# A change to a kernel

A Trainium2 kernel in raw Bass. Each change is traced through the code before it is run; then its result is given, and at the end why.

## The inputs

From the reference program:

~~~python
D_MODEL = 1024
BATCH = 1
SEQ = 512
DEPTH = 2
GRID_W = 64
CTX_LEN = 256
NORM_EPS = 1e-6
ROPE_BASE = 10000.0
N_MOD = 6
MLA_HEADS = 8
MLA_Q_LORA = 384
MLA_KV_LORA = 256
MLA_NOPE = 64
MLA_ROPE = 32
MLA_V = 64
MLA_WIDTH = MLA_HEADS * MLA_V
MLA_SCALE = (MLA_NOPE + MLA_ROPE) ** -0.5
ATTN_Q_BLOCK = 128
POOL_WINDOWS = (2, 4, 8, 16)
POOL_GROUPS = 4
POOL_GROUP_DIM = 128
POOL_WIDTH = POOL_GROUPS * POOL_GROUP_DIM
SWA_Q_HEADS = 8
SWA_KV_HEADS = 2
SWA_HEAD_DIM = 64
SWA_WINDOW = 128
SWA_BLOCK = 128
SWA_WIDTH = SWA_Q_HEADS * SWA_HEAD_DIM
SWA_SCALE = SWA_HEAD_DIM ** -0.5
N_BRANCHES = 3
IN_SPLITS = (MLA_Q_LORA, MLA_KV_LORA, MLA_ROPE, POOL_WIDTH, SWA_Q_HEADS * SWA_HEAD_DIM, SWA_KV_HEADS * SWA_HEAD_DIM, SWA_KV_HEADS * SWA_HEAD_DIM, N_BRANCHES * D_MODEL)
IN_OFFSETS = tuple(sum(IN_SPLITS[:j]) for j in range(len(IN_SPLITS) + 1))
IN_WIDTH = IN_OFFSETS[-1]
N_EXPERTS = 64
TOP_K = 8
N_GROUPS = 8
TOPK_GROUPS = 4
D_EXPERT = 256
D_SHARED = 256
~~~

The reference program's inputs, by name, type and shape:

~~~text
x: float32 [1, 512, 1024]
c: float32 [1, 1024]
ctx: float32 [1, 256, 1024]
c_ctx: float32 [1024]
w_mod: float32 [2, 1024, 6144]
b_mod: float32 [2, 6144]
g_mix: float32 [2, 1024]
g_ffn: float32 [2, 1024]
w_in: float32 [2, 1024, 5024]
g_mla_q: float32 [2, 384]
g_mla_kv: float32 [2, 256]
w_mla_uq: float32 [2, 384, 768]
w_mla_ukv: float32 [2, 256, 1024]
w_pool: float32 [2, 4, 128, 128]
pool_scale: float32 [2, 512]
swa_sink: float32 [2, 8]
w_br_mla: float32 [2, 512, 1024]
w_br_pool: float32 [2, 512, 1024]
w_br_swa: float32 [2, 512, 1024]
w_out: float32 [2, 1024, 1024]
w_router: float32 [2, 1024, 64]
router_bias: float32 [2, 64]
w_exp_gate: float32 [2, 64, 1024, 256]
w_exp_up: float32 [2, 64, 1024, 256]
w_exp_down: float32 [2, 64, 256, 1024]
w_sh_gate: float32 [2, 1024, 256]
w_sh_up: float32 [2, 1024, 256]
w_sh_down: float32 [2, 256, 1024]
g_final: float32 [1024]
~~~

## The kernel

This version passes the check below. Parts that the changes do not touch are left out, as marked.

~~~python
from contextlib import ExitStack
import concourse.bass as bass
from concourse import mybir
F32, F32R, BF16, I32 = mybir.dt.float32, mybir.dt.float32r, mybir.dt.bfloat16, mybir.dt.int32
ALU, ACT, AX = mybir.AluOpType, mybir.ActivationFunctionType, mybir.AxisListType
P = 128
D, DEPTH, SEQ, CTX = 1024, 2, 512, 256
DK = D // P
TOK = CTX + SEQ
NT, CT = TOK // P, CTX // P
EPS = 1e-6
QL, KVL, ROPE, POOLW, SWQ, SWKV = 384, 256, 32, 512, 512, 128
# ... lines 13 to 18 left out
E, DE, TOPK, GROUPS, KEEP = 64, 256, 8, 8, 4
# ... lines 20 to 24 left out
TABN = 120
UNROLL = 4
DEPTH_W = 4
LISTN = E * MAXB
HROW = D + E
RING, SLOT = 3, 4096
NVEC = 73
V_B, V_GM, V_GF, V_PS, V_GQ, V_GKV = 0, 48, 56, 64, 68, 71
# ... lines 33 to 40 left out
def active(l):
    return list(range(NT)) if l < DEPTH - 1 else list(range(CT, NT))
def max_blocks(l):
    return (len(active(l)) * P * TOPK + E * (P - 1)) // P
def max_turns(l):
    return -(-max_blocks(l) // UNROLL) * UNROLL
class Job:
# ... lines 48 to 55 stand in the diff
    if br == "m":
        return NT if t >= CT else CT
    return CT if t < CT else min(NT - 1, t + 1) - max(CT, t - 1) + 1 + CT
def make_plan():
# ... lines 60 to 66 stand in the diff
            counts["act"] += 1
            job.count = counts["act"]
        act_jobs.append(job)
    def add(kind, *args, drain=None, panel=None, buf=None, held=None):
        if drain is None:
            jobs.append(Job(kind, args, None, None, None, None, None))
            act_jobs.append(jobs[-1])
# ... lines 74 to 82 stand in the diff
        if held is None:
            in_turn(job)
        else:
            held.append(job)
        last[buf] = job
        jobs.append(job)
        names[(kind,) + args] = job
        for p in (panel if isinstance(panel, list) else [panel] if panel else []):
            if not panels or all(q[0] != p for q in panels):
                panels.append([p, job])
            for q in panels:
                if q[0] == p:
                    q[1] = job
    def modulation(l, p, *between):
        add("modr", l, p, drain="act", panel=("mod", l, p))
        for kind, args, kw in between:
            add(kind, *args, **kw)
        add("mod", l, p, drain="dve", panel=("mod", l, p))
# ... lines 101 to 107 left out
    def attention(l, br):
        items = [(t, h) for t in active(l) for h in range(HEADS)]
        stacked = [("stack", l)] if br == "s" else None
        def scores(i, held=None):
            if i < len(items):
                add("S", l, br, i, drain="act" if br == "m" else "dve", panel=stacked, buf=f"slot{i % 2}", held=held)
# ... lines 114 to 116 left out
        for p in range(len(items) // 2 + 2):
            modulated = rest.pop(0) if l == 0 and p in {"m": (2, 4, 6, 8), "s": (8,)}[br] and rest else None
            if modulated:
                add("modr", *modulated, drain="act", panel=("mod",) + modulated, buf="T")
# ... lines 121 to 123 left out
            for i in (2 * p, 2 * p + 1):
                if i < len(items):
                    for u in range(len(turned_units(key_count(l, br, items[i][0])))):
                        add("T", l, br, i, u, drain="dve" if i % 2 else "act", buf="T")
# ... lines 128 to 130 left out
            for t in late:
                add("yT", l, br, t, drain="dve", buf="T")
            late = []
            if modulated:
                add("mod", *modulated, drain="dve", panel=("mod",) + modulated, buf="T")
            if 1 <= p <= len(items) // 2:
                add("PV", l, br, 2 * p - 2, drain="dve", buf="O")
# ... lines 138 to 146 left out
    for l in range(DEPTH):
        A = active(l)
        for k in range(DK):
            add("h", l, k, drain=alt[k % 2])
        for c in range(2):
            add("ckv", l, c, drain="act", panel=("ckv", l))
        add("kr", l, drain="act", panel=("ckv", l))
        more_modulation(("rk", (l,), dict(drain="dve")))
        add("krp", l, drain="dve")
        for c in range(3):
            add("cq", l, c, drain="act", panel=("cq", l))
        more_modulation(("rq", (l,), dict(drain="dve")))
        for j in range(4):
            add("kn", l, j, drain=alt[j % 2], panel=("ukv", l))
        for t in range(NT):
            add("v", l, t, drain=alt[t % 2], panel=("ukv", l))
        more_modulation()
        for j in range(2):
            add("qr", l, j, drain="act", panel=("uq", l))
            add("qrp", l, j, drain="dve")
        for j in range(4):
            add("qn", l, j, drain=alt[j % 2], panel=("uq", l))
        attention(l, "m")
        add("ks", l, drain="act", panel=("ks", l))
        add("vs", l, drain="act", panel=("ks", l))
        add("ksp", l, drain="dve")
        for c in range(4):
            add("qs", l, c, drain="act", panel=[("qs", l), ("qs_high", l)])
            if c:
                add("qsp", l, c - 1, drain="dve")
        add("u", l, 0, drain="act", panel=("u", l))
        add("qsp", l, 3, drain="dve")
        for c in range(1, 4):
            add("u", l, c, drain="act", panel=("u", l))
        attention(l, "s")
        for g in range(4):
            add("pm", l, g, drain="dve", panel=("pm", l))
        for b in range(3):
            for n2 in range(DK // 2):
                jobs4 = [(k, (l, n2, b, c), dict(drain=e, panel=("merge", l, n2, b)))
# ... lines 187 to 192 left out
        assert not rest
        streams = (0, 1) if l < DEPTH - 1 else (0,)
# ... lines 195 to 219 stand in the diff
        add("tail", l)
    return jobs, act_jobs, names, panels
def build(nc, x, c, ctx, c_ctx, w_mod, b_mod, g_mix, g_ffn, w_in, g_mla_q, g_mla_kv, w_mla_uq, w_mla_ukv, w_pool,
          pool_scale, swa_sink, w_br_mla, w_br_pool, w_br_swa, w_out, w_router, router_bias, w_exp_gate, w_exp_up,
# ... lines 224 to 227 left out
    LISTS = [nc.dram_tensor(f"slot_list{l}", [P * LISTN, 1], I32, kind="Internal").ap() for l in range(DEPTH)]
# ... lines 229 to 231 left out
    with ExitStack() as stack:
        def sb(name, n, dt=F32, rows=P):
            return stack.enter_context(nc.sbuf_tensor(name, [rows, n], dt))
        def sem(name):
            return stack.enter_context(nc.semaphore(name))
# ... lines 237 to 245 left out
        VY = region("region_v", 6144)
        C = region("region_c", 4608)
        ring = region("ring", RING * SLOT)
# ... lines 249 to 275 left out
        tab = sb("tab", 2 * TABN + 8, I32, 1)
# ... lines 277 to 332 left out
        fb = C[:, 0:2048].rearrange("p (a n) -> p a n", a=2)
        junk = C[:, 2048:3072]
# ... lines 335 to 340 stand in the diff
        slots = C[:, 3200:3200 + LISTN].bitcast(I32)
        s1_shared = C[:, 3584:4096].rearrange("p (a n) -> p a n", a=2)
# ... lines 343 to 346 left out
        WSL = [K, VY, ring[:, 0:6144], ring[:, 6144:12288]]
        wgu = [w[:, 0:4096].rearrange("p (g k n) -> p g k n", g=2, k=DK) for w in WSL]
        WSL_r = [K_r, VY_r, ring_r[:, 0:6144], ring_r[:, 6144:12288]]
        wgu_lo = [w[:, 0:4096].rearrange("p (g k n) -> p g k n", g=2, k=DK) for w in WSL_r]
        wgu_hi = [v.rearrange("p (g k n) -> p g k n", g=2, k=2) for v in (
# ... lines 352 to 354 left out
        PS = stack.enter_context(nc.psum_tensor("ps", [P, 4096], F32))
        slot = {name: PS[:, 512 * at:512 * (at + n)] for name, (at, n) in BANKS.items()}
# ... lines 357 to 359 left out
        s_con, s_vec, s_mask = sem("s_con"), sem("s_vec"), sem("s_mask")
        s_vecs = [sem(f"s_vecs{l}") for l in range(DEPTH)]
        s_panel = [sem(f"s_panel{i}") for i in range(RING)]
        filled = sem("filled")
        drained = {"act": sem("drained_act"), "dve": sem("drained_dve")}
        s_x, s_xs, s_xr = sem("s_x"), sem("s_xs"), sem("s_xr")
        s_csm, s_css = sem("s_csm"), sem("s_css")
        ssq_ready, var_ready, rstd_ready, xn_ready = sem("ssq_ready"), sem("var_ready"), sem("rstd_ready"), sem("xn_ready")
        pre_ssq, pre_var, pre_rstd, summed = sem("pre_ssq"), sem("pre_var"), sem("pre_rstd"), sem("summed")
        rms_rec, rms_sqrt, cn_ready = sem("rms_rec"), sem("rms_sqrt"), sem("cn_ready")
        roped, rope_copied = sem("roped"), sem("rope_copied")
        max_ready, exp_ready, rden_ready = sem("max_ready"), sem("exp_ready"), sem("rden_ready")
        sink_sum, sink_exp = sem("sink_sum"), sem("sink_exp")
        h_high, h_low, w_high, w_low = sem("h_high"), sem("h_low"), sem("w_high"), sem("w_low")
        y_high, y_low = sem("y_high"), sem("y_low")
        piece_high, piece_low = sem("piece_high"), sem("piece_low")
        q_stacked, k_stacked = [sem("q_high"), sem("q_low")], [sem("k_high"), sem("k_low")]
        u_zero, pooled = sem("u_zero"), sem("pooled")
        x_new, f_ready, s_h = sem("x_new"), sem("f_ready"), [sem("s_h0"), sem("s_h1")]
        w_ready, s_w = sem("w_ready"), [sem("s_w0"), sem("s_w1")]
        sh_silu, sh_ready, s_sh = sem("sh_silu"), sem("sh_ready"), [sem("s_sh0"), sem("s_sh1")]
        setup_dve, s_zero, tab_ready = sem("setup_dve"), sem("s_zero"), sem("tab_ready")
        s_turns = sem("s_turns")
# ... lines 383 to 388 stand in the diff
                                             "gu_part", "w_hi", "w_lo", "tr_done", "hT_done", "dn_done", "silu_done", "h_ready",
                                             "xgT_a", "xgT_b", "hT_ev", "y_a", "y_b", "gat0", "gat1", "gat2", "gat3",
                                             "scat0", "scat1", "listed", "list_in", "slots_ready", "in_ready", "out_ready")}
             for l in range(DEPTH)]
        s_choice, s_empty, placed = sem("s_choice"), sem("s_empty"), sem("placed")
        chain = {e: [sem(f"chain_{e}"), 0] for e in ("act", "dve", "pool")}
# ... lines 395 to 398 left out
        def after(eng, *name):
            j = names[name]
            eng.wait_ge(drained[j.drain], j.count)
# ... lines 402 to 421 left out
        def turning_done(eng, l, br, i):
            eng.wait_ge(filled, names["T", l, br, i, len(units(l, br, i)) - 1].fill)
# ... lines 424 to 489 left out
        def _(sp):
            sp.dma_start(con[:], consts).then_inc(s_con, 16)
            sp.dma_start(choices[:], choice).then_inc(s_choice, 16)
# ... lines 493 to 504 left out
            def kpn(w, a, b):
                return w[:, a:b].rearrange("(k p) n -> p k n", p=P)
            def panel_parts(key):
# ... lines 508 to 531 left out
                if kind == "merge":
                    n, b = key[2], key[3]
                    g0 = OFF_G + b * D + 256 * n
                    br = (w_br_mla, w_br_pool, w_br_swa)[b]
# ... lines 536 to 543 stand in the diff
            def load_panel(n):
                key, _ = panels[n]
                if n >= RING:
                    sp.wait_ge(filled, panels[n - RING][1].fill)
                for at, ks, src in panel_parts(key):
                    w = src.shape[2]
                    dst = ring[:, SLOT * (n % RING) + at:SLOT * (n % RING) + at + ks * w]
# ... lines 551 to 561 left out
            for l in range(DEPTH):
                sp.dma_start(LISTS[l].rearrange("(p n) a -> p (n a)", p=P), nobody).then_inc(s_empty, 16)
            for l in range(DEPTH):
                A = active(l)
# ... lines 566 to 568 left out
                sp.wait_ge(filled, names["yT", l, "m", NT - 1].fill)
                sp.dma_start(cs_s, rope_swa).then_inc(s_css, 16)
                load_until(("wo", l, 1))
                sp.wait_ge(filled, names["b", l, 3, 2, 1].fill)
                if l == 0:
                    sp.dma_start(XT[:, 0:CT, :], ctx[0].rearrange("(t p) d -> p t d", p=P)).then_inc(s_xr, 16)
# ... lines 575 to 588 stand in the diff
                    for g, w in enumerate((w_exp_gate, w_exp_up)):
                        sp.dma_start(wgu[s][:, g, :, :].rearrange("p k n -> p (k n)"),
                                     w[l][bass.ds(e, 1), :, :].rearrange("e (p k) n -> (e p) (k n)", p=P))\
                            .then_inc(sl[f"wgu{s}"], 16)
# ... lines 593 to 596 left out
                def expert(n):
                    return sp.value_load(tab[0:1, bass.ds(n, 1)], min_val=0, max_val=E - 1)
# ... lines 599 to 607 stand in the diff
                    load_gate_up(expert(n), n)
                    load_down(expert(n), n)
                with sp.Fori(0, max_turns(l) // UNROLL) as m:
                    with sp.If(UNROLL * m < n_blocks):
                        for r in range(UNROLL):
                            n = UNROLL * m + r
                            with sp.If(n + DEPTH_W < n_blocks):
                                e = expert(n + DEPTH_W)
                                sp.wait_ge(sl["gu_part"], 4 * (n + 1))
# ... lines 617 to 636 left out
        def _(pe):
            mm = nc.tensor.matmul
            def panel(key):
                at = loaded(pe, key)
                return ring[:, at:at + SLOT]
            def chunks(buf, k, w):
                return buf[:, 0:k * w].rearrange("p (k n) -> p k n", k=k)
# ... lines 644 to 671 left out
            def moe(l):
# ... lines 673 to 679 left out
                def gate_up(w, n):
# ... lines 681 to 683 left out
                    for c in range(4):
# ... lines 685 to 691 left out
                        last.then_inc(sl["gu_part"], 1)
# ... lines 693 to 700 left out
                with pe.Fori(0, max_turns(l) // UNROLL) as m:
                    with pe.If(UNROLL * m < n_blocks):
                        for r in range(UNROLL):
                            n, s, w, before = UNROLL * m + r + 1, (r + 1) % 2, (r + 1) % UNROLL, r
# ... lines 705 to 708 left out
                            with pe.If(n <= n_blocks):
                                pe.wait_ge(sl[f"wdn{before}"], 16 * (m + 1))
# ... lines 711 to 722 left out
            for job in jobs:
                kind, a = job.kind, job.args
                if job.drain:
                    ps = slot[job.slot]
                    for before in job.before:
                        pe.wait_ge(drained[before.drain], before.count)
# ... lines 729 to 868 left out
                elif kind in ("g", "b"):
                    l, n2, b, cc = a
                    buf = panel(("merge", l, n2, b))
# ... lines 872 to 903 left out
                elif kind == "o":
                    l, t = a
                    for half in range(2):
                        w = chunks(panel(("wo", l, half)), DK, 512)
                        if t == active(l)[0]:
# ... lines 909 to 912 left out
                elif kind == "f":
                    l, t = a
                    n = active(l).index(t)
                    pe.wait_ge(f_ready, n + 1 + (NT if l else 0))
# ... lines 917 to 923 stand in the diff
                elif kind == "sg":
                    l, t = a
                    w = panel(("shgu", l)).rearrange("p (g k n) -> p g k n", g=2, k=DK)
                    for k in range(DK):
                        last = mm(ps[:, 0:512], hT[:, k, t * P:t * P + P], w[:, :, k, :], start=k == 0, stop=k == DK - 1)
                elif kind == "sT":
                    l, t = a
                    after(pe, "sg", l, t)
                    n = active(l).index(t)
# ... lines 933 to 942 left out
                elif kind == "pos":
                    l, t = a
                    A = active(l)
                    pe.wait_ge(w_ready, A.index(t) + 1 + (NT if l else 0))
# ... lines 947 to 960 left out
                elif kind == "moe":
                    for before in fills[-3:]:
                        pe.wait_ge(drained[before.drain], before.count)
# ... lines 964 to 966 left out
                if job.drain:
                    last.then_inc(filled, 1)
        @block.scalar
        def _(act):
            A_ = nc.scalar.activation
            def copy(o, i):
                return A_(o, i, ACT.Copy)
            def copy_scaled(o, i, factor):
                return A_(o, i, ACT.Copy, scale=factor)
            def moe(l):
                sl = L[l]
                act.wait_ge(tab_ready, l + 1)
                n_blocks = act.value_load(tab[0:1, 2 * TABN:2 * TABN + 1], min_val=1, max_val=max_blocks(l))
                def tokens(s, count):
                    act.wait_ge(sl["tr_done"], count)
                    copy(xT_hi[s], m_tr.rearrange("p (k s) -> p k s", k=DK)).then_inc(sl["xgT_a"], 1)
# ... lines 983 to 996 stand in the diff
                tokens(1, 2)
                with act.Fori(0, max_turns(l) // UNROLL) as m:
                    with act.If(UNROLL * m < n_blocks):
                        for r in range(UNROLL):
                            n, s = UNROLL * m + r + 1, (r + 1) % 2
                            with act.If(n + 1 < n_blocks):
                                weights_of((r + 2) % UNROLL, m + (r + 2) // UNROLL + 1, n)
# ... lines 1004 to 1007 left out
                            with act.If(n <= n_blocks):
                                act.wait_ge(sl["dn_done"], n)
                                act.wait_ge(sl[f"scat{1 - s}"], 16 * (UNROLL // 2 * m + r // 2 + 1))
                                copy(yb[:, 1 - s, 0:512], m_y[:, 0:512]).then_inc(sl["y_a"], 1)
            def weights_high(l, i):
                at = loaded(act, gate_key(l, i))
                if i == 0:
                    act.wait_ge(filled, names["yT", l, "s", NT - 1].fill)
# ... lines 1016 to 1020 left out
            for job in act_jobs:
                kind, a, ps = job.kind, job.args, slot[job.slot] if job.drain else None
# ... lines 1023 to 1034 left out
                if mine:
                    act.wait_ge(filled, job.fill)
# ... lines 1037 to 1115 left out
                elif kind == "qsp":
# ... lines 1117 to 1121 left out
                    if a[1] == 3:
                        act.wait_ge(filled, panels[panel_no["stack", l] - RING][1].fill)
                        for kv in range(2):
                            for r in (64 * kv, 64 - 64 * kv):
                                copy(keys2(l)[r:r + 64, 0, kv, :], KS[64 * kv:64 * kv + 64, :]).then_inc(k_stacked[0], 1)
# ... lines 1127 to 1134 left out
                elif kind == "g":
# ... lines 1136 to 1139 left out
                    A_(sview(SG[:, i % 2, :], ev), pview(ps, ev), ACT.Sigmoid).then_inc(drained["act"], 1)
                    if a[1] == a[3] == 0 and a[2]:
# ... lines 1142 to 1144 left out
                        for k in range(4):
                            copy(y_hi[a[2]][:, k, t0:TOK], (Ym, Yp, Ys)[a[2]][:, k, t0:TOK]).then_inc(y_high, 1)
# ... lines 1147 to 1157 left out
                elif kind == "f":
                    last = copy(hT[:, :, a[1] * P:a[1] * P + P], ps.rearrange("p (k n) -> p k n", k=DK))
                elif kind == "r":
                    last = A_(scores[:, a[1] * E:a[1] * E + E], ps[:, 0:E], ACT.Sigmoid)
                elif kind == "sg":
                    n = active(l).index(a[1])
                    act.wait_ge(filled, job.fill)
                    A_(s1_shared[:, n % 2, :], ps[:, 0:DE], ACT.Silu).then_inc(sh_silu, 1)
# ... lines 1166 to 1171 stand in the diff
                        act.wait_ge(s_sh[n % 2], store_no(l, n) - 16)
                    last = copy(yb[:, n % 2, :], ps)
# ... lines 1174 to 1176 left out
                elif kind == "tail":
                    if l < DEPTH - 1:
# ... lines 1179 to 1197 left out
                if last is not None:
                    last.then_inc(drained["act"], 1)
                if kind == "S" and a[1] == "m" and a[2] in HALF:
                    k = HALF.index(a[2])
                    copy(h_hi[:, k, :], hT[:, k, :]).then_inc(h_high, 1)
                for i in split_now(kind, a) if kind != "qsp" else ():
                    key, at, high = split_piece(l, i)
                    loaded(act, key)
                    if i == 4:
                        act.wait_ge(filled, panels[panel_no["qs_high", l] - RING][1].fill)
                    elif i == 12:
                        act.wait_ge(filled, names["yT", l, "m", NT - 1].fill)
                    copy(high, ring[:, at:at + 512]).then_inc(piece_high, 1)
        @block.vector
        def _(dve):
            vec = nc.vector
            tt, ts, stt = vec.tensor_tensor, vec.tensor_scalar, vec.scalar_tensor_tensor
# ... lines 1215 to 1235 left out
            def route(l, t):
                sc = scores[:, t * E:t * E + E]
                sel, t1, t2, t3 = (rt[:, i * E:i * E + E] for i in range(4))
                n = active(l).index(t)
                g8 = t1.rearrange("p (g j) -> p g j", g=GROUPS)
                gs, rank, pen, v8 = (rsm[:, 8 * i:8 * i + 8] for i in range(4))
                total, inv = rsm[:, 32:33], rsm[:, 33:34]
                after(dve, "r", l, t)
                link(tt(sel, sc, bias[:, l * E:l * E + E], ALU.add))
                for g in range(GROUPS):
                    ins = vec.max(g8[:, g, :], sel[:, 8 * g:8 * g + 8])
                link(ins)
                link(tt(gs, g8[:, :, 0], g8[:, :, 1], ALU.add))
                gj = gs.unsqueeze(1).broadcast_to([P, GROUPS, GROUPS])
                gi = gs.unsqueeze(2).broadcast_to([P, GROUPS, GROUPS])
                v2, v3 = (v.rearrange("p (g j) -> p g j", g=GROUPS) for v in (t2, t3))
                tt(v2, gj, gi, ALU.is_gt)
                link(tt(v3, gj, gi, ALU.is_equal))
                link(tt(t3, t3, cst("lower"), ALU.mult))
                link(tt(t2, t2, t3, ALU.add))
                link(vec.tensor_reduce(rank, v2, AX.X, ALU.add))
                link(ts(rank, rank, float(KEEP), None, ALU.is_lt))
                link(ts(pen, rank, -NEG, NEG, ALU.mult, ALU.add))
                vs_ = sel.rearrange("p (g j) -> p g j", g=GROUPS)
                link(tt(vs_, vs_, rank.unsqueeze(2).broadcast_to([P, GROUPS, 8]), ALU.mult))
                link(tt(vs_, vs_, pen.unsqueeze(2).broadcast_to([P, GROUPS, 8]), ALU.add))
                link(vec.max(v8, sel))
                link(vec.match_replace(t1, v8, sel, -3e38))
                link(tt(t2, t1, sel, ALU.not_equal))
                vec.tensor_copy(Mb[:, t * E:t * E + E], t2)
                link(tt(t3, sc, t2, ALU.mult))
                link(vec.tensor_reduce(total, t3, AX.X, ALU.add))
                link(vec.reciprocal(inv, total))
                if n >= 2:
                    dve.wait_ge(s_w[n % 2], store_no(l, n) - 16)
                ts(Wt[:, n % 2, :], t3, inv, ROUTED, ALU.mult, ALU.mult).then_inc(w_ready, 1)
            def place_tokens(l, t, ps):
# ... lines 1273 to 1280 left out
                vec.tensor_reduce(b, past, AX.X, ALU.add).then_inc(drained["dve"], 1)
                dve.wait_ge(drained["dve"], names["pos", l, t].count)
# ... lines 1283 to 1287 left out
                ts(place[:, 8 * n:8 * n + 8], best[:], -1.0, None, ALU.add).then_inc(placed, 1)
            def moe(l):
# ... lines 1290 to 1294 left out
                def weights_of(w, n):
                    for c in range(4):
                        dve.wait_ge(sl["w_hi"], 4 * n + c + 1)
                        tt(wgu_lo[w][:, :, 2 * c:2 * c + 2, :], wgu[w][:, :, 2 * c:2 * c + 2, :], wgu_hi[c],
                           ALU.subtract).then_inc(sl["w_lo"], 1)
                def hidden(s, w, n):
                    e = dve.value_load(tab[0:1, bass.ds(n, 1)], min_val=0, max_val=E - 1)
                    dve.wait_ge(sl["silu_done"], n + 1)
                    stt(hb[:, s, :], s1[:, s, :], xg[w][:, bass.ds(e + D, 1)], m_gu[s][:, DE:2 * DE],
                        ALU.mult, ALU.mult).then_inc(sl["h_ready"], 1)
# ... lines 1305 to 1312 stand in the diff
                weights_of(1, 1)
                hidden(0, 0, 0)
                tokens(1, 2)
                turned_hidden(0, 0)
                with dve.Fori(0, max_turns(l) // UNROLL) as m:
                    with dve.If(UNROLL * m < n_blocks):
                        for r in range(UNROLL):
                            n, s = UNROLL * m + r + 1, (r + 1) % 2
                            with dve.If(n + 1 < n_blocks):
                                weights_of((r + 2) % UNROLL, n + 1)
# ... lines 1323 to 1361 left out
            for job in jobs:
                kind, a, ps = job.kind, job.args, slot[job.slot] if job.drain else None
# ... lines 1364 to 1366 left out
                if kind == "mod" and a == (0, 0):
# ... lines 1368 to 1370 left out
                    for t in range(NT):
                        ts(XN[:, t, :], XT[:, t, :], rstd[:, t:t + 1], None, ALU.mult).then_inc(xn_ready, 1)
# ... lines 1373 to 1380 left out
                if mine:
                    dve.wait_ge(filled, job.fill)
# ... lines 1383 to 1388 left out
                elif kind == "mod":
# ... lines 1390 to 1395 left out
                    if a[1] in (3, 11):
                        last.then_inc(drained["dve"], 1)
                        last = None
                        dve.wait_ge(drained["dve"], job.count)
# ... lines 1400 to 1412 left out
                elif kind in ("rq", "rk"):
# ... lines 1414 to 1416 left out
                    ts(v, pview(ps, ev), 1.0 / (KVL if i else QL), EPS, ALU.mult, ALU.add).then_inc(drained["dve"], 1)
                    dve.wait_ge(drained["dve"], job.count)
                    vec.reciprocal(v, v).then_inc(rms_rec, 1)
                    dve.wait_ge(rms_sqrt, 2 * l + 2 - i)
                    n, buf, g0 = (2, ckvT, V_GKV) if i else (3, cqT, V_GQ)
# ... lines 1422 to 1432 left out
                elif kind in ("qsp", "ksp"):
# ... lines 1434 to 1437 left out
                    if kind == "qsp":
                        dve.sem_inc(drained["dve"], 1)
# ... lines 1440 to 1458 left out
                elif kind == "S":
# ... lines 1460 to 1463 left out
                    dve.wait_ge(filled, job.fill)
# ... lines 1465 to 1467 left out
                    else:
# ... lines 1469 to 1477 left out
                        vec.tensor_tensor_reduce(Pb[:, i % 2, 0:w], ps[:, at:at + w], band, 1.0, ns, ALU.add, ALU.min,
                                                 b1).then_inc(drained["dve"], 1)
                        if h == HEADS - 1:
                            dve.wait_ge(drained["dve"], job.count)
# ... lines 1482 to 1486 left out
                elif kind == "PV":
                    _, br, i = a
                    t, h = attn(l, br, i)[:2]
                    vec.tensor_copy(Y[br][:, h // 2, t * P:t * P + P], ps[:, 0:P]).then_inc(drained["dve"], 1)
# ... lines 1491 to 1508 left out
                elif kind == "b":
# ... lines 1510 to 1521 left out
                    if cc == 0 and i + 1 < GATE_PANELS:
                        last.then_inc(drained["dve"], 1)
                        last = None
                        weights_low(l, i + 1)
                elif kind == "o":
# ... lines 1527 to 1536 left out
                    tt(XT[:, t, :], XT[:, t, :], otmp, ALU.add).then_inc(drained["dve"], 1)
# ... lines 1538 to 1540 left out
                    if n >= 2:
                        after(dve, "f", l, active(l)[n - 2])
                        dve.wait_ge(s_h[n % 2], store_no(l, n) - 16)
                    fr = fb[:, n % 2, :]
# ... lines 1545 to 1561 stand in the diff
                    link(vec.tensor_reduce(endc[0:E, 8:9], endc[0:E, 1:1 + MAXB], AX.X, ALU.add))
                    last = vec.tensor_copy(nbb[0:E, 0:1], endc[0:E, 8:9])
                elif kind == "end":
                    link(vec.tensor_copy(endc[0:E, 9:10], ps[0:E, 0:1]))
                    last = ts(Gb[0:E, :], cst("iotan", E), endc[0:E, 9:10], None, ALU.is_ge)
                elif kind == "tab":
                    ts(tabf[0:1, 0:TABN], ps[0:1, 0:TABN], float(E - 1), None, ALU.min)
                    link(tt(tabf[0:1, TABN:2 * TABN], cst("iotan", 1), ps[0:1, 128:128 + TABN], ALU.subtract))
                    link(ts(tabf[0:1, TABN:2 * TABN], tabf[0:1, TABN:2 * TABN], float(MAXB - 1), None, ALU.min))
# ... lines 1571 to 1573 left out
                    last.then_inc(drained["dve"], 1)
                    last = None
                    dve.wait_ge(drained["dve"], job.count)
# ... lines 1577 to 1582 left out
                if last is not None:
                    last.then_inc(drained["dve"], 1)
                elif kind in ("krp", "qrp", "ksp"):
                    dve.sem_inc(drained["dve"], 1)
# ... lines 1587 to 1590 left out
                for i in split_now("S" if kind == "T" else kind, a) if kind == "qsp" or kind == "T" and a[3] == 0 else ():
                    _, at, high = split_piece(l, i)
                    dve.wait_ge(piece_high, PIECES * l + i + 1)
                    tt(ring_r[:, at:at + 512], ring[:, at:at + 512], high, ALU.subtract).then_inc(piece_low, 1)
        @block.gpsimd
        def _(pool):
# ... lines 1597 to 1604 left out
            pool.wait_ge(s_row, 32 * DEPTH)
# ... lines 1606 to 1615 left out
            for l in range(DEPTH):
                A, sl = active(l), L[l]
                pool.wait_ge(filled, names["yT", l, "m", NT - 1].fill)
# ... lines 1619 to 1621 left out
                for g in range(4):
# ... lines 1623 to 1634 left out
                    for start, n in ((UL, SEQ), (UC, CTX))[:2 if l < DEPTH - 1 else 1]:
# ... lines 1636 to 1638 left out
                        link(ins)
                    for start, n in ((UL, SEQ), (UC, CTX))[:2 if l < DEPTH - 1 else 1]:
# ... lines 1641 to 1660 stand in the diff
                pool.wait_ge(tab_ready, l + 1)
                n_blocks = pool.value_load(tab[0:1, 2 * TABN:2 * TABN + 1], min_val=1, max_val=max_blocks(l))
                def column(n):
                    return pool.value_load(tab[0:1, bass.ds(n + TABN, 1)], min_val=0, max_val=LISTN - 1)
                def gather(w, n, free=None):
                    at = column(n)
                    if free is not None:
                        pool.wait_ge(sl["h_ready"], free)
                    gp.tensor_copy(idx_in[:, w:w + 1], slots[:, bass.ds(at, 1)]).then_inc(sl["in_ready"], 1)
# ... lines 1670 to 1673 left out
                def add_block(s, k, before):
                    at = column(k)
                    pool.wait_ge(sl[f"scat{s}"], 16 * (before + 1))
                    gp.tensor_copy(idx_out[:, s:s + 1], slots[:, bass.ds(at, 1)]).then_inc(sl["out_ready"], 1)
# ... lines 1678 to 1682 left out
                                            yb[:, s, :], None, bounds_check=TOK - 1, oob_is_err=False,
                                            compute_op=ALU.add).then_inc(sl[f"scat{s}"], 16)
# ... lines 1685 to 1691 stand in the diff
                    pool.wait_ge(s_sh[s], store_no(l, len(A) - 2 + s))
                pool.wait_ge(s_acc1, 16 * (NT + (len(A) if l else 0)))
# ... lines 1694 to 1711 left out
def constants():
# ... lines 1713 to 1741 left out
    def rope(dim):
# ... lines 1743 to 1746 left out
        for p in range(P):
            part, f = p % dim // n, p % n
            pos = (t // 64 if part < 2 else t % 64).astype(np.float32)
# ... lines 1750 to 1772 left out
~~~

## The check

Each version is built for the chip and then run in the instruction-level simulator with its race detector on. The run must end, and the outputs must be finite and agree with the reference within bounds. A version can fail by a data race, a semaphore race, a deadlock, NaN or inf, wrong values, a read of memory that it has not written, or a refusal by the build. The simulator fills memory that was never written with NaN and refuses most reads of bytes that still belong to an earlier tile. The race detector takes semaphore waits and drains, with what follows from them, as order. Queue order serves between TensorE's matmuls and transposes, except in the row-tile case below; on another engine it does not order a compute instruction's write after an earlier compute instruction's read, whatever the distance. It also counts as data races, when nothing orders them, two engines on one PSUM bank and 32-partition quadrant, reads included; two matmuls from different row tiles of one tiling mode into one bank and quadrant; and two Pool instructions in which different Q7 cores both read or both write the same 16 partitions, the cores being counted from each operand's start partition. A wait on an engine's compute instruction covers its earlier compute instructions. Most reads of SBUF or PSUM bytes last written under another tensor's name are refused, padding included.

## Change 1, to the kernel above

~~~diff
--- before.py
+++ after.py
@@ -48,8 +48,10 @@
     def __init__(self, kind, args, drain, slot, fill, count, before):
         self.kind, self.args, self.drain, self.slot, self.fill, self.count = kind, args, drain, slot, fill, count
         self.before = before
-BANKS = {"slot0": (0, 2), "slot1": (2, 2), "slot2": (4, 2), "T0": (4, 1), "T1": (5, 1), "T2": (6, 1), "O": (7, 1)}
-SHARED = {"slot2": ("T0", "T1"), "T0": ("slot2",), "T1": ("slot2",)}
+BANKS = {"slot0": (0, 2), "slot1": (2, 2), "slot2": (4, 2), "T0": (4, 1), "T1": (5, 1), "T2": (6, 1), "O": (7, 1),
+         "E0": (6, 1), "E1": (7, 1)}
+SHARED = {"slot2": ("T0", "T1"), "T0": ("slot2",), "T1": ("slot2",), "E0": ("T2",), "E1": ("O",), "T2": ("E0",), "O": ("E1",)}
+RINGS = {"slot": 3, "T": 3, "E": 2}
 def turned_units(n):
     return [list(range(n))] if n <= 3 else [[0, 1, 2], list(range(3, n))]
 def key_count(l, br, t):
@@ -60,7 +62,7 @@
     jobs, names, panels = [], {}, []
     act_jobs = []
     counts = {"act": 0, "dve": 0}
-    used = {"slot": 0, "T": 0, "fill": 0}
+    used = {"slot": 0, "T": 0, "E": 0, "fill": 0}
     last = {}
     def in_turn(job):
         if job.drain == "act":
@@ -74,9 +76,9 @@
             return
         counts["dve"] += drain == "dve"
         used["fill"] += 1
-        if buf in (None, "T"):
+        if buf is None or buf in RINGS:
             ring = buf or "slot"
-            buf = f"{ring}{used[ring] % 3}"
+            buf = f"{ring}{used[ring] % RINGS[ring]}"
             used[ring] += 1
         before = [last.pop(b) for b in (buf,) + SHARED.get(buf, ()) if b in last]
         job = Job(kind, args, drain, buf, used["fill"], counts["dve"], before)
@@ -195,25 +197,45 @@
         for which in ("gt1", "A2", "B2"):
             for s in streams:
                 add("bc", l, which, s, drain="act")
-        for i, t in enumerate(A):
-            add("o", l, t, drain="dve", panel=[("wo", l, 0), ("wo", l, 1)])
-            if i:
-                add("f", l, A[i - 1], drain="act")
-        add("f", l, A[-1], drain="act")
-        for t in A:
-            add("r", l, t, drain="act", panel=("router", l))
-        for i, t in enumerate(A):
-            add("sg", l, t, drain="dve", panel=("shgu", l))
-            if i < len(A) - 1:
-                add("pos", l, t, drain="dve")
-            if i == len(A) - 2:
-                add("pos", l, A[-1], drain="dve")
-                add("cnt", l, drain="dve")
-                add("end", l, drain="dve")
-                add("tab", l, drain="dve")
-            for u in A[i - 1:i] + (A[-1:] if i == len(A) - 1 else []):
-                add("sT", l, u, drain="act")
-                add("sd", l, u, drain="act", panel=("shd", l))
+        N = len(A)
+        def shared(n, kinds):
+            for kind in kinds:
+                add(kind, l, A[n], drain="dve" if kind == "sg" else "act", panel=("shgu" if kind == "sg" else "shd", l)
+                    if kind != "sT" else None)
+        def routed(kind, n):
+            add(kind, l, A[n], drain="act" if kind == "r" else "dve", buf="E")
+        for n in range(N):
+            add("o", l, A[n], drain="dve", panel=[("wo", l, 0), ("wo", l, 1)])
+            if n >= 1:
+                add("f", l, A[n - 1], drain="act")
+            if n >= 2:
+                routed("r", n - 2)
+            if n >= 3:
+                routed("pos", n - 3)
+        shared(0, ("sg",))
+        add("f", l, A[N - 1], drain="act")
+        routed("r", N - 2)
+        routed("pos", N - 3)
+        shared(1, ("sg",))
+        routed("r", N - 1)
+        routed("pos", N - 2)
+        shared(0, ("sT",))
+        shared(2, ("sg",))
+        routed("pos", N - 1)
+        add("cnt", l, drain="dve", buf="E")
+        shared(0, ("sd",))
+        shared(1, ("sT",))
+        add("end", l, drain="dve", buf="E")
+        shared(3, ("sg",))
+        add("tab", l, drain="dve", buf="E")
+        shared(1, ("sd",))
+        shared(2, ("sT",))
+        for n in range(4, N):
+            shared(n, ("sg",))
+            shared(n - 2, ("sd",))
+            shared(n - 1, ("sT",))
+        shared(N - 2, ("sd",))
+        shared(N - 1, ("sT", "sd"))
         add("moe", l)
         for s in streams:
             add("bc", l, "gt2", s, drain="act")
@@ -335,6 +357,7 @@
         otmp = C[:, 3072:4096]
         Wt = rt[:, 4 * E:6 * E].rearrange("p (a n) -> p a n", a=2)
         tabf = rt[0:1, 0:2 * TABN + 8]
+        router_w = VY[:, 0:DK * E]
         xg = [w[:, HROW * i:HROW * i + HROW] for w in (C, HT) for i in range(2)]
         hb = C[:, 2176:2688].rearrange("p (a n) -> p a n", a=2)
         hTb = C[:, 2688:3200].rearrange("p (a n) -> p a n", a=2)
@@ -383,6 +406,7 @@
         cT_zero = sem("cT_zero")
         s_row, s_hz, s_acc1, sink_neg = sem("s_row"), sem("s_hz"), sem("s_acc1"), sem("sink_neg")
         s_comb, combined, s_out = [sem(f"s_comb{i}") for i in range(NT)], sem("combined"), sem("s_out")
+        s_router = sem("s_router")
         s_gfin, fin_ready = sem("s_gfin"), sem("fin_ready")
         loops_done, layer_done = sem("loops_done"), sem("layer_done")
         L = [{n: sem(f"{n}_{l}") for n in ("wgu0", "wgu1", "wgu2", "wgu3", "wdn0", "wdn1", "wdn2", "wdn3",
@@ -536,8 +560,6 @@
                     return [(0, DK, kpn(w_in[l], g0, g0 + 256)), (2048, 4, kpn(br[l], 256 * n, 256 * n + 256))]
                 if kind == "wo":
                     return [(0, DK, kpn(w_out[l], 512 * key[2], 512 * key[2] + 512))]
-                if kind == "router":
-                    return [(0, DK, kpn(w_router[l], 0, E))]
                 if kind == "shgu":
                     return [(0, DK, kpn(w_sh_gate[l], 0, DE)), (2048, DK, kpn(w_sh_up[l], 0, DE))]
                 return [(0, 2, kpn(w_sh_down[l], 0, D))]
@@ -575,14 +597,13 @@
                     sp.dma_start(XT[:, CT:NT, :], x[0].rearrange("(t p) d -> p t d", p=P)).then_inc(s_xr, 16)
                 else:
                     sp.dma_start(XT[:, CT:NT, :], XS[CTX:TOK, :].rearrange("(t p) d -> p t d", p=P)).then_inc(s_xr, 16)
+                sp.dma_start(router_w.rearrange("p (k n) -> p k n", k=DK), kpn(w_router[l], 0, E)).then_inc(s_router, 16)
                 load_until(("shd", l))
                 sl = L[l]
                 def store_shared(n):
                     after(sp, "sd", l, A[n])
                     sp.dma_start(ACC[0][A[n] * P:A[n] * P + P, :], yb[:, n % 2, :]).then_inc(s_sh[n % 2], 16)
                 sp.wait_ge(filled, names["o", l, A[-1]].fill)
-                for n in range(len(A) - 2):
-                    store_shared(n)
                 sp.wait_ge(tab_ready, l + 1)
                 n_blocks = sp.value_load(tab[0:1, 2 * TABN:2 * TABN + 1], min_val=1, max_val=max_blocks(l))
                 def load_gate_up(e, s):
@@ -599,9 +620,11 @@
                 for n in range(2):
                     load_gate_up(expert(n), n)
                     load_down(expert(n), n)
+                for n in range(2):
+                    store_shared(n)
                 sp.wait_ge(sl["listed"], 16 * TOPK * len(A))
                 sp.dma_start(slots, LISTS[l].rearrange("(p n) a -> p (n a)", p=P)).then_inc(sl["list_in"], 16)
-                for n in (len(A) - 2, len(A) - 1):
+                for n in range(2, len(A)):
                     store_shared(n)
                 sp.wait_ge(filled, names["sd", l, A[-1]].fill)
                 for n in range(2, DEPTH_W):
@@ -917,7 +940,8 @@
                     last = turn(ps, [(k * P, fb[:, n % 2, k * P:k * P + P]) for k in range(DK)])
                 elif kind == "r":
                     l, t = a
-                    w = chunks(panel(("router", l)), DK, E)
+                    w = chunks(router_w, DK, E)
+                    pe.wait_ge(s_router, 16 * (l + 1))
                     after(pe, "f", l, t)
                     for k in range(DK):
                         last = mm(ps[:, 0:E], hT[:, k, t * P:t * P + P], w[:, k, :], start=k == 0, stop=k == DK - 1)
@@ -983,14 +1007,12 @@
                 def weights_of(w, turns, before):
                     act.wait_ge(sl[f"wgu{w}"], 32 * turns)
                     for c in range(4):
-                        if before is not None:
-                            act.wait_ge(sl["gu_part"], 4 * before + c + 1)
+                        act.wait_ge(sl["gu_part"], 4 * before + c + 1)
                         copy(wgu_hi[c], wgu[w][:, :, 2 * c:2 * c + 2, :]).then_inc(sl["w_hi"], 1)
                 def silu(s, count):
                     act.wait_ge(sl["gu_part"], 4 * count)
                     A_(s1[:, s, :], m_gu[s][:, 0:DE], ACT.Silu).then_inc(sl["silu_done"], 1)
                 act.sem_inc(sl["y_a"], 1)
-                weights_of(0, 1, None)
                 tokens(0, 1)
                 weights_of(1, 1, 0)
                 silu(0, 1)
@@ -1166,6 +1188,12 @@
                 elif kind == "sT":
                     n = active(l).index(a[1])
                     last = copy(hTb[:, n % 2, :], ps[:, 0:DE])
+                    if n == len(active(l)) - 1:
+                        last.then_inc(drained["act"], 1)
+                        last = None
+                        act.wait_ge(L[l]["wgu0"], 32)
+                        for c in range(4):
+                            copy(wgu_hi[c], wgu[0][:, :, 2 * c:2 * c + 2, :]).then_inc(L[l]["w_hi"], 1)
                 elif kind == "sd":
                     n = active(l).index(a[1])
                     if n >= 2:
@@ -1305,8 +1333,6 @@
                 def turned_hidden(s, n):
                     dve.wait_ge(sl["hT_done"], n + 1)
                     vec.tensor_copy(hTb[:, s, :], m_h).then_inc(sl["hT_ev"], 1)
-                dve.wait_ge(sl["list_in"], 16)
-                ts(slots, slots, 3, None, ALU.logical_shift_right).then_inc(sl["slots_ready"], 1)
                 dve.sem_inc(sl["y_b"], 1)
                 weights_of(0, 0)
                 tokens(0, 1)
@@ -1545,17 +1571,16 @@
                     link(stt(fr, XT[:, t, :], rstd[:, t:t + 1], BC["A2", s], ALU.mult, ALU.mult))
                     tt(fr, fr, BC["B2", s], ALU.add).then_inc(f_ready, 1)
                 elif kind == "r":
-                    if active(l).index(a[1]) < 2:
-                        route(l, a[1])
+                    route(l, a[1])
+                elif kind == "sT" and a[1] == active(l)[-1]:
+                    dve.wait_ge(L[l]["list_in"], 16)
+                    ts(slots, slots, 3, None, ALU.logical_shift_right).then_inc(L[l]["slots_ready"], 1)
                 elif kind == "sg":
                     n = active(l).index(a[1])
                     dve.wait_ge(sh_silu, n + 1 + (NT if l else 0))
                     last = tt(hb[:, n % 2, :], s1_shared[:, n % 2, :], ps[:, DE:2 * DE], ALU.mult)
                 elif kind == "pos":
                     place_tokens(l, a[1], ps)
-                    n = active(l).index(a[1])
-                    if n + 2 < len(active(l)):
-                        route(l, active(l)[n + 2])
                 elif kind == "cnt":
                     link(vec.tensor_copy(endc[0:E, 0:1], ps[0:E, 0:1]))
                     link(ts(endc[0:E, 1:1 + MAXB], cst("thr", E), endc[0:E, 0:1], None, ALU.is_lt))
@@ -1641,20 +1666,28 @@
                         ins = gp.tensor_tensor(u[:, start:start + n], w[:, start:start + n], u[:, start:start + n], ALU.subtract)
                     ins.then_inc(pooled, 1)
                     pool.wait_ge(pooled, 4 * l + g + 1)
-                for n, t in enumerate(A):
+                def store_rows(n, t):
                     pool.wait_ge(f_ready, n + 1 + (NT if l else 0))
                     pool.dma_start(H[t * P:t * P + P, 0:D], fb[:, n % 2, :]).then_inc(s_h[n % 2], 16)
                     pool.dma_start(ACC[1][t * P:t * P + P, :].rearrange("p (a n) -> p a n", a=4), zr).then_inc(s_acc1, 16)
-                pool.wait_ge(s_choice, 16)
-                pool.wait_ge(s_empty, 16 * DEPTH)
-                for n, t in enumerate(A):
+                def store_gates(n, t):
                     pool.wait_ge(w_ready, n + 1 + (NT if l else 0))
                     pool.dma_start(H[t * P:t * P + P, D:HROW], Wt[:, n % 2, :]).then_inc(s_w[n % 2], 16)
+                def store_lists(n, t):
                     pool.wait_ge(placed, n + 1 + (NT if l else 0))
                     for j in range(TOPK):
                         at = bass.IndirectOffsetOnAxis(ap=place[:, 8 * n + j:8 * n + j + 1], axis=0)
                         pool.indirect_dma_start(LISTS[l], at, choices[:, 8 * t + j:8 * t + j + 1], None)\
                             .then_inc(sl["listed"], 16)
+                pool.wait_ge(s_choice, 16)
+                pool.wait_ge(s_empty, 16 * DEPTH)
+                for n in range(len(A) + 3):
+                    if n < len(A):
+                        store_rows(n, A[n])
+                    if 2 <= n < len(A) + 2:
+                        store_gates(n - 2, A[n - 2])
+                    if n >= 3:
+                        store_lists(n - 3, A[n - 3])
                 for s in range(2):
                     for q in (s_h, s_w):
                         pool.wait_ge(q[s], store_no(l, len(A) - 2 + s))
@@ -1685,7 +1718,7 @@
                 pool.wait_ge(sl["slots_ready"], 1)
                 for w in range(2):
                     gather(w, w)
-                pool.wait_ge(filled, names["sd", l, A[-1]].fill)
+                pool.wait_ge(filled, names["sg", l, A[-1]].fill)
                 for w in range(2, UNROLL):
                     gather(w, w)
                 for s in range(2):
~~~

### Trace

1. The hunks in order.
 - BANKS, SHARED, RINGS, used: new PSUM buffers E0 (bank 6) and E1 (bank 7), rotating by 2 and tied to T2 and O.
 - Schedule: o, f, r, pos are interleaved; sg, sT, sd become a pipeline; r, pos, cnt, end, tab go to E.
 - router_w = VY[:, 0:512], new semaphore s_router; the router panel is removed from the ring.
 - sp: loads router_w; stores shared tiles 0 and 1 after the loads of experts 0 and 1, tiles 2.. after the list load.
 - pe "r": waits s_router.
 - act: block 0's wgu_hi copies move from moe into the last sT job. dve: the slots shift moves there too; every r job calls route.
 - pool: rows, gates and lists are interleaved; gathers 2 and 3 wait for the last sg, not the last sd.

2. PSUM. Slots end at bank 5 (slot2 = banks 4 and 5), so E shares only with T2 and O. `before` pops the last user of the buffer and of its partner, in both directions, so a first E0 waits for T2's drain and a later T2 for E0's. For N=6 the E order is r0 E0, r1 E1, pos0 E0, r2 E1, pos1 E0, r3 E1, pos2 E0, r4 E1, pos3 E0, r5 E1, pos4 E0, pos5 E1, cnt E0, end E1, tab E0. Each waits for its predecessor's drain. tab reads up to column 256 of 512. No bank conflict.

3. Does "moe" still wait for every bank, with `fills[-3:]`? N=6 ends in sg5, sd3, sT4, sd4, sT5, sd5. The last three drain on act. sg5 drains on dve, but sT5 begins with `after(pe, "sg", l, t)`, and dve's count there lies beyond tab. For N=4 the last are sd2, sT3, sd3, with sg3 behind sT3. Covered.

4. router_w. sp has passed `names["b", l, 3, 2, 1].fill`, PE's last merge read, before the load. VY is overwritten by expert 1 only after tab_ready; tab follows pos5, which needs w_ready 6, which needs r5. The wait `16 * (l + 1)` meets one DMA per layer. Writer and reader both use the VY name. Whether anything else live sits in VY[0:512] during o is in left-out lines.

5. hT for sg: "sg" has no wait on f. sg0 comes after r3 (N=6) or r1 (N=4), sg1 after r4 or r2, sg2 after r5 or r3. Each r did `after(pe, "f", l, t)` and PE queues in order, so tiles 0, 1, 2.. are drained before their sg.

6. C overlap: otmp is C[3072:4096], s1_shared C[3584:4096]. Does sg0 start before dve's o5 is through with otmp? Default slots run o4, f3, o5, f4, sg0, so sg0's `before` is f3, and f4 needs only f_ready of tile 4. PE gives no order after o5. act takes jobs in turn, and o5 stands before sg0 in act_jobs. If act takes part in tile 5's norm, as the semaphores ssq_ready and rstd_ready suggest, it has waited for XT, whose write `tt(XT..., otmp, ALU.add)` is otmp's last read. That act branch is left out, so this rests on an unseen line.

7. Shared buffers.
 - hb: sg2 rewrites half 0 after sT0; sg3 after sT1; sg4 after sT2; sg5 after sT3. dve waits filled of its own sg, which covers them.
 - s1_shared: sg2's Silu follows sT0, which waited for sg0's drain; sg3 follows sT1.
 - hTb: sT2 after sd0, sT3 after sd1, sT4 after sd2, sT5 after sd3. All hold. N=4: sT3 after sd1 too.
 - yb: sd2 waits for store 0 through `s_sh`.

8. Is there a cycle through sp? sp waits tab_ready, loads experts 0 and 1, then stores 0 and 1. sd2 is the first to need store 0, and it follows tab on PE. Then sp waits `listed`, 128·N: pool's last list needs placed N, from pos(N-1), before tab. Store 2 follows the list load; sd4 needs it. act's wait at sT5 for wgu0 32 needs only sp's first load. dve's wait for list_in at the last sT needs `listed` and sp's stores 0 and 1, hence sd1, earlier in every queue. No cycle.

9. Pool against dve. Step n on dve: o n, route n-2, pos n-3. Pool step n: rows n, gates n-2, lists n-3. o n needs row store n-2, pool step n-2, which needs nothing beyond dve's step n-2. route n at dve's step n+2 needs gates n-2, pool step n, whose prior lists n-4 are placed. The tail N..N+2 handles gates N-2, N-1 and lists N-3..N-1. Order and counts agree with `n + 1`.

10. dve neighbours. Route n ends with an unlinked read of t3 and inv; the next route or place_tokens follows. The old order also had route t+1 before pos t, so this adjacency is not new. Later links cover earlier instructions before t3 is rewritten. Mb is per tile, and PE's pos waits w_ready.

11. Gathers. 0 and 1 write C[0:2176] (fb, the start of junk). slots_ready now comes after dve's sg5, which waited sh_silu of act's sg5; f's reads of fb are past, the H stores are awaited by s_h and s_w. hb starts at 2176, so sd is untouched. Gathers 2 and 3 write HT, whose last PE reader is sg5: `filled` of that sg covers it. The `s_sh` waits still stand before the scatters.

12. Slots. LISTN is 384 if MAXB is 6, so C[3200:3584] misses hTb and s1_shared, and the shift during sd5 touches neither. MAXB itself is left out.

13. wgu_hi. The act copies run while PE may be at sd5, which reads hTb and the shd panel. The four views' regions are left out. w_hi gets 4 increments per layer before weights_of(1), as dve's `4 * n + c + 1` expects; gu_part at count 0 was vacuous and is gone. drained is incremented before the wgu0 wait, so sd5 is not held.

14. Ring. Dropping one panel shifts later slots; users compute positions through `loaded` and panel_no. shd now waits for wo 0's last fill, which is o5, and follows shgu; sg0 needs only shgu. One semaphore is added, small growth. router_w feeds an ordinary fp32 matmul from SBUF, legal.

15. Weighing. No printed line shows a fault. The riskiest access is act's Silu into s1_shared against otmp in o5, closed by act's turn at o5 if its norm part waits there. Second are the unseen homes of wgu_hi, scores and rt, used earlier than before. A data race would be the likeliest failure; the forecast is a pass.

Verdict before the run: it passes the check (chance of passing: 70 in 100).

### Result

The version passed the check. It also gave the right result on a Trainium2 chip.

## Why change 1 passed

A near version deadlocked:

~~~text
DeadlockException: Deadlock detected!
simulate(): machine quiescent with 13 timeline(s) still parked — deadlock:
  Core 0: DVE waits for SP, SP waits for DVE.
  The program has branches, so an instruction said to be still to come may never run.
  Core 0: DVE is stuck at I-15910 (TensorScalarPtr, kernel.py:1579): list_in_1 (Sem241) is 0 and must be >= 16. SP I-669 (DMACopy, kernel.py:626) would add 16, but comes 27 instructions after I-590, where SP is stuck.
  Core 0: SP is stuck at I-590 (TensorLoad, kernel.py:608): tab_ready (Sem161) is 1 and must be >= 2. DVE I-15924 (EventSemaphore, just before kernel.py:1319) would add 1, but comes 8 instructions after I-15910, where DVE is stuck.
[cut]
~~~

From that version to this one:

~~~diff
--- before.py
+++ after.py
@@ -1573,9 +1573,9 @@
                 elif kind == "r":
                     route(l, a[1])
+                elif kind == "sT" and a[1] == active(l)[-1]:
+                    dve.wait_ge(L[l]["list_in"], 16)
+                    ts(slots, slots, 3, None, ALU.logical_shift_right).then_inc(L[l]["slots_ready"], 1)
                 elif kind == "sg":
                     n = active(l).index(a[1])
-                    if n == len(active(l)) - 1:
-                        dve.wait_ge(L[l]["list_in"], 16)
-                        ts(slots, slots, 3, None, ALU.logical_shift_right).then_inc(L[l]["slots_ready"], 1)
                     dve.wait_ge(sh_silu, n + 1 + (NT if l else 0))
                     last = tt(hb[:, n % 2, :], s1_shared[:, n % 2, :], ps[:, DE:2 * DE], ALU.mult)
~~~

The riskiest move takes DVE's wait for `list_in` and the `slots` shift out of `moe(l)`, where they followed the `tab` job, into the job list. The rule comes from the code. SP issues the list load only after `sp.wait_ge(tab_ready, l + 1)`, and the near version's message shows that DVE raises `tab_ready`. So on DVE the `list_in` wait must come after the `tab` job in both layers.

The line that keeps this right is `elif kind == "sT" and a[1] == active(l)[-1]:`. The last `sT` comes from `shared(N - 1, ("sT", "sd"))`, after `tab` for N = 6 and N = 4.

The near version waited in the last `sg`. In layer 0 (N = 6) that is sg5, from `for n in range(4, N)`, after `tab`. In layer 1 (N = 4) that loop is empty and the last `sg` is `shared(3, ("sg",))`, one line before `add("tab", ...)`.

The message fits. `tab_ready` is 1, so layer 0 went through. DVE I-15910 waits for `list_in_1`, which SP I-669 would raise. SP is stuck at I-590 on `tab_ready` >= 2, and the increment, I-15924, comes 8 instructions after I-15910 on DVE.

The trace in hindsight. The forecast was right. Step 8 decided the deadlock question and found no cycle, but it never placed DVE's `list_in` wait against `tab` in each layer. That order, with sg3 before `tab` at N = 4, is the real risk.

Step 3 is incomplete for N = 4. There sg3 comes before `tab`, so the wait for sg3's drain does not cover `tab` as the wait for sg5's drain does with six tiles. The printed order that does reach it is another: PE's "moe" waits for sd3's drain, act waits for `wgu0` in sT3 before it takes sd3, and SP loads `wgu0` only after `tab_ready`.

Step 13 is false in "gu_part at count 0 was vacuous and is gone". The old call passed `None`, so no `gu_part` wait ran for block 0. What went is the `if before is not None` guard; the waits stay, and `weights_of(1, 1, 0)` waits for 1 to 4.

Steps 4, 6, 12 and 13 rested on left-out lines: the use of VY, act's turn at the `o` job, MAXB, the `wgu_hi` regions. The passed check settles these for the simulator; the chip run shows only a right result.

To carry over. When a wait moves from after a job list into one of its jobs, write out the order for every layer's tile count, and check that the job still follows the one on that engine which lets the awaited transfer be issued. Here `sg` of the last tile comes after `tab` with six tiles and before it with four.
